# A change to a kernel

A Trainium2 kernel in Tile. Each change is traced through the code before it is run; then its result is given, and at the end why.

## The inputs

From the reference program:

~~~python
D_MODEL = 1024
BATCH = 1
SEQ = 512
DEPTH = 1
CHUNK = 64
D_CONV = 1024
CONV_WIDTH = 3
HEAD_DIM = 64
N_HEADS = 16
D_ATT = N_HEADS * HEAD_DIM
Q_BLOCK = 128
N_GROUPS = 4
EXPERTS_PER_GROUP = 8
N_EXPERTS = N_GROUPS * EXPERTS_PER_GROUP
TOP_K = 2
D_EXPERT = 512
MOE_BLOCK = 256
EPS = 1e-6
SPLITS = (D_CONV, D_CONV, D_CONV, D_ATT, D_ATT, D_ATT, N_HEADS, D_MODEL, D_MODEL)
D_IN_PROJ = sum(SPLITS)
kernel_name = "hybrid_conv_fox_hiermoe_block"
_drawn_inputs = setup_inputs
def setup_inputs(seed: int = 0) -> dict:
    key = jax.random.key(seed)
    ks = jax.random.split(key, 20)
    f32 = jnp.float32
    nrm = lambda k, shape, fan: jax.random.normal(k, shape, f32) * (fan ** -0.5)
    return {
        "x": jax.random.normal(ks[0], (BATCH, SEQ, D_MODEL), f32),
        "norm_mix_g": 1.0 + 0.02 * jax.random.normal(ks[1], (D_MODEL,), f32),
        "w_in": nrm(ks[2], (D_MODEL, D_IN_PROJ), D_MODEL),
        "conv_w": nrm(ks[3], (CONV_WIDTH, D_CONV), CONV_WIDTH),
        "conv_b": 0.01 * jax.random.normal(ks[4], (D_CONV,), f32),
        "b_forget": jax.random.uniform(ks[5], (N_HEADS,), f32, 1.0, 6.0),
        "w_conv_out": nrm(ks[6], (D_CONV, D_MODEL), D_CONV),
        "w_att_out": nrm(ks[7], (D_ATT, D_MODEL), D_ATT),
        "w_out": nrm(ks[8], (D_MODEL, D_MODEL), D_MODEL),
        "norm_ffn_g": 1.0 + 0.02 * jax.random.normal(ks[9], (D_MODEL,), f32),
        "w_router_group": nrm(ks[10], (D_MODEL, N_GROUPS), D_MODEL),
        "w_router_expert": nrm(ks[11], (N_GROUPS, D_MODEL, EXPERTS_PER_GROUP), D_MODEL),
        "w_e_gate": nrm(ks[12], (N_EXPERTS, D_MODEL, D_EXPERT), D_MODEL),
        "w_e_up": nrm(ks[13], (N_EXPERTS, D_MODEL, D_EXPERT), D_MODEL),
        "w_e_down": nrm(ks[14], (N_EXPERTS, D_EXPERT, D_MODEL), D_EXPERT),
        "norm_final_g": 1.0 + 0.02 * jax.random.normal(ks[15], (D_MODEL,), f32),
    }
def setup_inputs(seed=0):
    import zlib
    import numpy as np
    out = dict(_drawn_inputs(seed))
    spreads = {}
    factors = {'conv_b': 4.929, 'norm_final_g': 2.864}
    for name, (base, spread) in spreads.items():
        noise = np.random.default_rng([zlib.crc32(name.encode()), seed]).standard_normal(out[name].shape)
        drawn = base * np.exp(spread * noise) if base else spread * noise
        out[name] = __import__('jax').numpy.asarray(drawn.astype(out[name].dtype))
    for name, factor in factors.items():
        out[name] = (out[name] * factor).astype(out[name].dtype)
    return out
~~~

## The kernel

This version passes the check below. Parts that the changes do not touch are left out, as marked.

~~~python
import math
from contextlib import ExitStack
from itertools import islice
import numpy as np
import concourse.bass as bass
import concourse.bacc as _bacc
import concourse.tile as _tile
from concourse import bass_utils, mybir
from concourse.masks import make_identity
from concourse._compat import with_exitstack
F32 = mybir.dt.float32
F32R = mybir.dt.float32r
BF = mybir.dt.bfloat16
I32 = mybir.dt.int32
U32 = mybir.dt.uint32
AF = mybir.ActivationFunctionType
ALU = mybir.AluOpType
AX = mybir.AxisListType
PSUM = bass.MemoryType.PSUM
DRAM = bass.MemoryType.DRAM
P = 128
T = 512
D = 1024
NK = D // P
NTB = T // P
NH = 16
DH = 64
EPS = 1e-6
CW = 256
NEG = -1e30
BIG = 1 << 16
NB_B = 6
NHALF, XHALF = 5, 1
GRP = 3
GROUPS = [2] + [3] * 10
ORDER = [p + 16 * j for p in range(16) for j in range(2)]
COL_B, COL_C, COL_U = 0, 1024, 2048
COL_Q, COL_K, COL_V = 3072, 4096, 5120
COL_F, COL_GC, COL_GA = 6144, 6160, 7184
@with_exitstack
def block_kernel(ctx, tc, x, norm_mix_g, w_in, conv_w, conv_b, b_forget, w_conv_out,
# ... lines 42 to 46 left out
    const = ctx.enter_context(tc.tile_pool(name="const", bufs=1))
    dram = ctx.enter_context(tc.tile_pool(name="dram", bufs=1, space=DRAM))
    identf = const.tile([P, P], F32, name="identf")
    make_identity(nc, identf)
    identb = const.tile([P, P], BF, name="identb")
    nc.vector.tensor_copy(identb, identf)
    maskb = const.tile([P, P], BF, name="maskb")
# ... lines 54 to 56 left out
    eps_t = const.tile([P, 1], F32, name="eps_t")
    nc.vector.memset(eps_t, EPS)
    wrm = const.tile([P, P], BF, name="wrm")
    nc.vector.memset(wrm, 0.0)
    def warm(ps, n, rhs=None):
        if rhs is None:
            ps, rhs = ps.rearrange("p (a b) -> p a b", b=P), wrm.unsqueeze(1).to_broadcast([P, T // P, P])
        for _ in range(n):
            nc.tensor.matmul(ps, wrm, rhs, start=True, stop=True)
    wraw = ctx.enter_context(tc.tile_pool(name="wraw", bufs=2))
    whl = ctx.enter_context(tc.tile_pool(name="whl", bufs=NHALF))
    ph1 = ExitStack()
    hpool = ph1.enter_context(tc.tile_pool(name="hpool", bufs=1))
    psp = ph1.enter_context(tc.tile_pool(name="psp", bufs=2, space=PSUM))
    def split(src, hi, lo, eng=nc.vector):
        nc.scalar.activation(hi, src, AF.Copy)
        eng.tensor_sub(lo, src, hi.bitcast(F32))
    HK = NK // 2
    def half(name, pool=whl):
        return (pool.tile([P, HK * CW], F32R, tag="whi", name=f"whi_{name}"),
                pool.tile([P, HK * CW], F32R, tag="wlo", name=f"wlo_{name}"))
    def load_w(src, name):
        return split_w(load_raw(src, name), name)
    def load_raw(src, name):
        raw = wraw.tile([P, NK, CW], F32, tag="wraw", name=f"raw_{name}")
        nc.sync.dma_start(raw, src.rearrange("(k p) f -> p k f", p=P))
        return raw
    def split_w(raw, name):
        res = ([], [])
        for i in range(2):
            hl = [t.rearrange("p (k f) -> p k f", k=HK) for t in half(f"{name}_{i}")]
            split(raw[:, i * HK:(i + 1) * HK], hl[0], hl[1])
            for r, t in zip(res, hl):
                r.append(t)
        return res
    def blk(t, k, sl):
        return t[k // HK][:, k % HK, sl] if isinstance(t, list) else t[:, k, sl]
    def mm3(ps, lhs, rhs, lsl, rsl, mid=None):
        i = 0
        for k in range(NK):
            if k == HK and mid:
                mid()
            for a, b in ((0, 0), (0, 1), (1, 0)):
                nc.tensor.matmul(ps, blk(lhs[a], k, lsl), blk(rhs[b], k, rsl),
                                 start=i == 0, stop=i == 3 * NK - 1)
                i += 1
    hT = (hpool.tile([P, NK, T], F32R, name="hT_hi"), hpool.tile([P, NK, T], F32R, name="hT_lo"))
    def rsqrt_steps(pairs, pool):
        cs = []
        for i, (dst, ss) in enumerate(pairs):
            v, vh, y, t = (pool.tile([P, ss.shape[1]], F32, tag=f"rs_{c}{i}", name=f"rs_{c}{i}") for c in "vhyt")
# ... lines 108 to 129 left out
    def rsqrt(pairs, pool):
        for _ in rsqrt_steps(pairs, pool):
            pass
    attx = ExitStack()
    att = attx.enter_context(tc.tile_pool(name="att", bufs=2, side="right"))
    ps_s = attx.enter_context(tc.tile_pool(name="ps_s", bufs=2, space=PSUM))
    ps_t = attx.enter_context(tc.tile_pool(name="ps_t", bufs=2, space=PSUM))
    ps_o = attx.enter_context(tc.tile_pool(name="ps_o", bufs=2, space=PSUM))
    def pt_tile(a, i):
        return att.tile([P, 1408], F32R, tag=f"PT{a}{i}", name=f"PT{a}{i}", bufs=1)
    def p_tile(name):
        return att.tile([P, 1280], F32, tag="P", name=name)
    vv = {}
    def v_tiles(g):
        for j in range(2):
            vv[2 * g + j] = att.tile([P, NTB, 2, 2, DH], F32R, tag="v", name=f"v{2 * g + j}", bufs=3)
    def v_out(g, t0, ps):
        n = ps.shape[1]
        for j in range(2):
            hi, lo = (vv[2 * g + j][:, t0:t0 + n, :, a] for a in range(2))
            pj = ps[:, :, j * P:(j + 1) * P].rearrange("p t (r d) -> p t r d", r=2)
            nc.scalar.activation(hi, pj, AF.Copy)
            nc.vector.tensor_sub(lo, pj, hi.bitcast(F32))
    qk = {}
    def qk_mm(nm, pair, w, early=False):
        ps = (ps_o if early else psp).tile([P, T], F32, tag="o" if early else "proj", name=f"ps{nm}{pair}")
        j = pair % 2
        mm3(ps, w, hT, slice(j * P, (j + 1) * P), slice(0, T))
        return ps
    def qk_out(nm, pair, ps):
        if nm == "q":
            sc = 1.0 / math.sqrt(DH)
            qs = att.tile([P, 2, T], F32R, tag="q", name=f"q{pair}", bufs=3)
        else:
            kh = att.tile([P, 2, T], F32R, tag="khi", name=f"khi{pair}", bufs=3)
            kl = att.tile([P, T], F32R, tag="klo", name=f"klo{pair}", bufs=3)
# ... lines 166 to 176 left out
    def proj_qk(g):
        for nm, c0 in (("q", COL_Q), ("k", COL_K)):
            w = load_w(w_in[:, c0 + g * CW:c0 + (g + 1) * CW], f"{nm}{g}")
            for pair in (2 * g, 2 * g + 1):
                qk_out(nm, pair, qk_mm(nm, pair, w))
                yield
    NV = 4 * NK
    cols = const.tile([P, NV], F32, name="cols")
    ncd = dram.tile([NH, T], F32, name="ncd")
    with tc.tile_pool(name="s0", bufs=2) as s0:
        xs = [s0.tile([P, D], F32, name=f"xt{tb}", bufs=1) for tb in range(NTB)]
        gmix = s0.tile([P, D], F32, name="gmix", bufs=1)
        vrow = s0.tile([NV, P], F32, name="vrow", bufs=1)
        bfb = s0.tile([P, NH], F32, name="bfb", bufs=1)
        fz = s0.tile([P, NTB, NH], F32, name="fz", bufs=1)
        VW = CW + NH
        with tc.manual_schedule():
            nc.sync.dma_start(xs[0], x[0:P])
            nc.scalar.dma_start(gmix, norm_mix_g.rearrange("(o d) -> o d", o=1).to_broadcast([P, D]))
            sq0 = s0.tile([P, 1], F32, name="sq0", bufs=1)
# ... lines 197 to 216 left out
            ss = [s0.tile([P, 1], F32, name=f"ss{tb}", bufs=1) for tb in range(NTB)]
            rstd = [s0.tile([P, 1], F32, name=f"rstd{tb}", bufs=1) for tb in range(NTB)]
            psv = {}
            def square(tb):
                sq = s0.tile([P, D], F32, tag="sq", name="sq", bufs=1)
                nc.scalar.activation(sq, xs[tb], AF.Square, accum_out=ss[tb])
            def factors(*tbs):
                return rsqrt_steps([(rstd[tb], ss[tb]) for tb in tbs], s0)
            pts = {}
            def scale_x(tb, h):
                hs = slice(h * T, (h + 1) * T)
                nc.vector.scalar_tensor_tensor(xs[tb][:, hs], xs[tb][:, hs], rstd[tb], gmix[:, hs],
                                               op0=ALU.mult, op1=ALU.mult)
            def transp_x(tb):
                for k4 in range(2):
                    pt = ps_t.tile([P, 4, P], F32, tag="t", name="pt")
                    for k in range(4):
                        kk = 4 * k4 + k
                        nc.tensor.transpose(pt[:, k], xs[tb][:, kk * P:(kk + 1) * P], identf)
                    pts[k4] = pt
            def split_x(tb, k4):
                ks, ts_ = slice(4 * k4, 4 * k4 + 4), slice(tb * P, (tb + 1) * P)
                nc.scalar.activation(hT[0][:, ks, ts_], pts[k4], AF.Copy)
                nc.vector.tensor_sub(hT[1][:, ks, ts_], pts[k4], hT[0][:, ks, ts_].bitcast(F32))
            def lo_v(i):
                for eng, ks in ((nc.vector, slice(0, 2)), (nc.gpsimd, slice(2, 4))):
                    eng.tensor_sub(vw[1][i][:, ks], raws[i][:, ks], vw[0][i][:, ks].bitcast(F32))
            def v_mm(tb, i):
                if i == 0:
                    psv[tb] = (psp if tb % 2 else ps_o).tile([P, 1, VW], F32, tag="proj" if tb % 2 else "o",
                                                             name=f"psv{tb}")
                for a, b in ((0, 0), (1, 0), (0, 1)):
                    for k in range(i * HK, (i + 1) * HK):
                        nc.tensor.matmul(psv[tb][:, 0], blk(hT[a], k, slice(tb * P, (tb + 1) * P)),
                                         blk(vw[b], k, slice(0, VW)),
                                         start=k == 0 and a == b, stop=k == NK - 1 and b == 1)
            def v_end(tb):
                v_out(0, tb, psv[tb])
                nc.vector.tensor_add(fz[:, tb], psv[tb][:, 0, CW:VW], bfb)
            warm(ps_o.tile([P, T], F32, tag="o", name="pwarm0"), 20)
# ... lines 257 to 310 left out
            pv = ps_s.tile([P, T], F32, tag="s", name="pv")
# ... lines 312 to 315 left out
            az, e, e2, s, s2, acc = (s0.tile([P, NTB, NH], F32, name=f"f_{c}", bufs=1)
# ... lines 317 to 332 left out
            pf = ps_t.tile([NH, T], F32, tag="t", name="pf")
            for tb in range(NTB):
                nc.tensor.transpose(pf[:, tb * P:(tb + 1) * P], acc[:, tb], identf)
            zero = s0.tile([NH, T], F32, name="zero", bufs=1)
            nc.gpsimd.memset(zero, 0.0)
            ncum = s0.tile([NH, T], F32, name="ncum", bufs=1)
# ... lines 339 to 343 left out
    opool = ph1.enter_context(tc.tile_pool(name="opool", bufs=1))
    NSG = 3
    sgp = opool.tile([P, NSG, T], F32, name="sgp")
    def gate_units():
        for fb in range(NSG):
            if fb % 2 == 0:
                w = load_w(w_in[:, COL_GA + fb * P:COL_GA + fb * P + CW], f"ga{fb}")
            ps = psp.tile([P, T], F32, tag="proj", name=f"pga{fb}")
            mm3(ps, w, hT, slice((fb % 2) * P, (fb % 2 + 1) * P), slice(0, T))
            nc.scalar.activation(sgp[:, fb], ps, AF.Sigmoid)
            yield
    oT = (opool.tile([P, NK, T], F32R, tag="ohi", name="oT_hi"),
          opool.tile([P, NK, T], F32R, tag="olo", name="oT_lo"))
    PT_OFF = (0, 512, 896, 1152)
    PT_Q0 = (0, 128, 256, 256)
    P_OFF = (0, 128, 384, 768)
    with attx:
# ... lines 361 to 366 left out
        def proj_v(g):
            w = load_w(w_in[:, COL_V + g * CW:COL_V + (g + 1) * CW], f"v{g}")
            v_tiles(g)
            for t2 in range(2):
                ps = psp.tile([P, 2, CW], F32, tag="proj", name=f"psv{g}_{t2}")
                for j in range(2):
                    tb = 2 * t2 + j
                    mm3(ps[:, j], hT, w, slice(tb * P, (tb + 1) * P), slice(0, CW))
                v_out(g, 2 * t2, ps)
                yield
        def gen_units():
            for g in range(1, 4):
                gen = proj_qk(g)
                yield from islice(gen, 3)
                yield from proj_v(g)
                yield from gen
            yield from gate_units()
        st = {}
        def scores(h):
# ... lines 386 to 388 left out
            nct = att.tile([P, T], F32, tag="nct", name=f"nct{h}")
            nc.scalar.dma_start(nct, ncd[h:h + 1].to_broadcast([P, T]))
            Pt = p_tile(f"P{h}")
            mx = att.tile([P, NTB], F32, tag="mx", name=f"mx{h}")
            sm = att.tile([P, NTB], F32, tag="sm", name=f"sm{h}")
            for qb in range(NTB):
                kw = (qb + 1) * P
                n = max(kw, 256)
                ps = ps_s.tile([P, T], F32, tag="s", name=f"s{h}_{qb}")
# ... lines 398 to 415 left out
        def transp(h):
            Pt = st.pop(h)
            PT = PTs[h % 2]
            for kb in range(NTB):
                ps = ps_t.tile([P, T], F32, tag="t", name=f"t{h}_{kb}")
                n = (NTB - kb) * P
                for qb in range(kb, NTB):
                    nc.tensor.transpose(ps[:, (qb - kb) * P:(qb - kb + 1) * P],
                                        Pt[:, P_OFF[qb] + kb * P:P_OFF[qb] + (kb + 1) * P], identf)
                o = PT_OFF[kb] + (P if kb == 3 else 0)
                nc.scalar.activation(PT[0][:, o:o + n], ps[:, :n], AF.Copy)
                nc.vector.tensor_sub(PT[1][:, o:o + n], ps[:, :n], PT[0][:, o:o + n].bitcast(F32))
        def pvmm(h):
            pair, r = h // 2, (h % 2) * DH
            v = vv[pair]
            PT = PTs[h % 2]
            po = ps_o.tile([P, T], F32, tag="o", name=f"o{h}")
# ... lines 433 to 440 left out
            of = att.tile([P, T], F32, tag="of", name=f"of{h}", bufs=1)
# ... lines 442 to 447 left out
        def run_units(upto):
            nonlocal done
            while done < upto:
                next(units)
                done += 1
        NU = 18 + NSG
# ... lines 454 to 464 left out
    x2p = ctx.enter_context(tc.tile_pool(name="x2p", bufs=1, side="right"))
    rt = ctx.enter_context(tc.tile_pool(name="rt", bufs=1, side="right"))
    h2d = dram.tile([T, D], F32, name="h2d")
    iot512 = rt.tile([P, T], F32, name="iot512")
    iotf = iot512[:, 0:P]
    me8s = rt.tile([P, NTB, 8], F32, name="me8s")
    exs = rt.tile([P, NTB, 5], F32, name="exs")
    cnt = rt.tile([P, 32], F32, name="cnt")
    cmi = rt.tile([P, 1], I32, name="cmi")
    M12s = rt.tile([P, NTB, 2, 32], BF, name="M12s")
    A12 = rt.tile([P, NTB, 2, DH], BF, name="A12")
    rks = rt.tile([P, NTB, 2], F32, name="rks")
    rs2 = rt.tile([P, NTB], F32, name="rs2")
    gfd = rt.tile([P, 32], F32, name="gfd")
    gidx = rt.tile([P, 16], I32, name="gidx")
    xos = ExitStack()
    ps_a = xos.enter_context(tc.tile_pool(name="ps_a", bufs=2, space=PSUM, side="right"))
    mgs = ExitStack()
    mga = mgs.enter_context(tc.tile_pool(name="mga", bufs=1, side="right"))
    if True:
        mT = (mga.tile([P, NK, T], F32R, name="mT_hi"), mga.tile([P, NK, T], F32R, name="mT_lo"))
        with tc.tile_pool(name="mg", bufs=2, side="right") as mg, \
                tc.tile_pool(name="ps_m", bufs=4, space=PSUM) as ps_m:
            ioti = mg.tile([P, T], I32, tag="sg", name="ioti")
            nc.gpsimd.iota(ioti, pattern=[[1, T]], base=0, channel_multiplier=0)
            nc.vector.tensor_copy(iot512, ioti)
            m = x2p.tile([P, NK, T], F32, name="m")
            x2 = m.rearrange("p (b k) t -> p b (k t)", b=NTB)
            def gated(w_src, src, col, last):
                for c in range(D // CW):
# ... lines 495 to 502 left out
                    for j in range(2):
                        fb = 2 * c + j
                        sl = slice(j * P, (j + 1) * P)
                        if last or fb >= NSG:
                            pg = ps_m.tile([P, T], F32, tag="m", name=f"pg{col}_{fb}")
                            mm3(pg, wg, hT, sl, slice(0, T))
                            sg = mg.tile([P, T], F32, tag="sg", name=f"sg{col}_{fb}")
# ... lines 510 to 512 left out
                        py = ps_m.tile([P, T], F32, tag="m", name=f"py{col}_{fb}")
# ... lines 514 to 523 left out
            tT = (opool.tile([P, NK, T], F32R, tag="ohi", name="tT_hi"),
                  opool.tile([P, NK, T], F32R, tag="olo", name="tT_lo"))
            for c in range(D // CW):
                pcs = {}
                for nm, col in (("c", COL_C), ("u", COL_U), ("b", COL_B)):
                    w = load_w(w_in[:, col + c * CW:col + (c + 1) * CW], f"{nm}{c}")
                    for j in range(2):
                        fb = 2 * c + j
                        ps = ps_m.tile([P, T], F32, tag="m", name=f"p{nm}{fb}")
                        mm3(ps, w, hT, slice(j * P, (j + 1) * P), slice(0, T))
                        if nm == "c":
                            cs = mg.tile([P, T], F32, tag="cs", name=f"cs{fb}")
                            nc.scalar.activation(cs, ps, AF.Copy)
                            pcs[j] = cs
                        elif nm == "u":
                            zz = mg.tile([P, T + 2], F32, tag="zz", name=f"zz{fb}")
                            nc.vector.memset(zz[:, 0:2], 0.0)
                            nc.vector.tensor_mul(zz[:, 2:], ps, pcs[j])
                            acc = mg.tile([P, T], F32, tag="acc", name=f"acc{fb}")
# ... lines 543 to 545 left out
                            for i in (1, 2):
                                nc.vector.scalar_tensor_tensor(acc, zz[:, i:i + T], cw[i], acc,
                                                               op0=ALU.mult, op1=ALU.add)
                            pcs[j] = acc
                        else:
# ... lines 551 to 555 left out
        wrawb = ctx.enter_context(tc.tile_pool(name="wrawb", bufs=NB_B))
        whx = ctx.enter_context(tc.tile_pool(name="whx", bufs=XHALF))
        xtp = ctx.enter_context(tc.tile_pool(name="xtp", bufs=1))
# ... lines 559 to 561 left out
        def chunk_ap(part, n, i):
            e = ORDER[n]
            src = w_e_down[e, i * CW:(i + 1) * CW] if part == "d" else \
                (w_e_gate if part == "g" else w_e_up)[e, i * T:(i + 1) * T]
            return src.rearrange("(k p) f -> p k f", p=P)
        def chunk(part, n, i, raw=None, eng=nc.sync):
            if raw is None:
                c = nchunk[0]
                nchunk[0] += 1
                pool = early[c] if c < len(early) else late[(c - len(early)) % len(late)]
                name = f"raw_{part}{ORDER[n]}_{i}"
                raw = (moa.tile([P, NK * CW], F32, tag="X", name=name, bufs=1) if pool is None else
                       pool.tile([P, NK * CW], F32, tag="wraw", name=name))
            src = chunk_ap(part, n, i)
            v = raw.rearrange("p (k f) -> p k f", k=src.shape[1])
            eng.dma_start(v, src)
            return v
        def use_order():
            yield ("g", 0, 0)
            for n in range(33):
                if n < 32:
                    yield ("g", n, 1)
                for part in "ud" if n == 31 else "du":
                    for i in range(2):
                        if part == "d" and n > 0:
                            yield (part, n - 1, i)
                        if part == "u" and n < 32:
                            yield (part, n, i)
                if n + 1 < 32:
                    yield ("g", n + 1, 0)
        uses, loaded = list(use_order()), {}
        held = [("u", 0, 1), ("d", 0, 0), ("d", 0, 1)]
        loads = [u for u in uses if u not in held]
        def prefetch(n, eng=nc.sync):
            for _ in range(n):
                u = loads.pop(0)
                loaded[u] = chunk(*u, eng=eng)
        def load_held(us, eng=nc.sync, parts=range(2)):
            for u in us:
                if u[0] == "u":
                    loaded[u] = chunk(*u, raw=moa.tile([P, NK * CW], F32, tag="XT", name="raw_u"))
                    continue
                if u not in loaded:
                    loaded[u] = [moa.tile([P, D], F32, tag="Y", name=f"yraw{i}") if u[2] == 0 else
                                 xtp.tile([P, D], F32, tag=f"xt{i + 2}", name=f"xraw{i}") for i in range(2)]
                for i in parts:
                    eng.dma_start(loaded[u][i], chunk_ap(*u)[:, i])
        def take():
            u = uses.pop(0)
            while u not in loaded:
                prefetch(1)
            return loaded.pop(u)
        def rows(raws):
            return [raw[i] if isinstance(raw, list) else raw[:, i] for raw in raws for i in range(2)]
        nhalf = [0]
        def split_hi(raw, i, name):
            pool = whl if nhalf[0] % (NHALF + XHALF) != 1 else whx
            nhalf[0] += 1
            hl = [t.rearrange("p (k f) -> p k f", k=2) for t in half(f"{name}_{i}", pool)]
            nc.scalar.activation(hl[0], raw[:, 2 * i:2 * i + 2], AF.Copy)
            return hl
        def split_lo(raw, i, hl, eng=nc.vector):
            eng.tensor_sub(hl[1], raw[:, 2 * i:2 * i + 2], hl[0].bitcast(F32))
            return hl
        def split_half(raw, i, name, early=False):
            return split_lo(raw, i, split_hi(raw, i, name), nc.gpsimd if early else nc.vector)
        rx = xos.enter_context(tc.tile_pool(name="rx", bufs=1))
        xo_ = xos.enter_context(tc.tile_pool(name="xo", bufs=2))
        ps_b = xos.enter_context(tc.tile_pool(name="ps_b", bufs=2, space=PSUM))
        ps_c = xos.enter_context(tc.tile_pool(name="ps_c", bufs=2, space=PSUM))
        if True:
            gffn = rx.tile([P, D], F32, name="gffn")
            nc.sync.dma_start(gffn, norm_ffn_g.rearrange("(o d) -> o d", o=1).to_broadcast([P, D]))
            wr = rx.tile([P, NK, 40], F32, name="wr")
            nc.vector.memset(wr[:, :, 36:40], 0.0)
            gcol = rx.tile([P, NK], F32, name="gcol")
# ... lines 638 to 643 left out
            vhl = rx.tile([P, NTB, 2], F32, name="vhl")
            onesb = rx.tile([P, P], BF, name="onesb")
            nc.vector.memset(onesb, 1.0)
            trib = rx.tile([P, P], BF, name="trib")
            nc.gpsimd.affine_select(out=trib, in_=onesb, pattern=[[1, P]], compare_op=ALU.is_gt,
                                    fill=0.0, base=0, channel_multiplier=-1)
            gl = rx.tile([P, NTB, 5], F32, name="gl")
            sst = rx.tile([P, NTB, 4], F32, name="sst")
            pads = rx.tile([P, 40], BF, name="pads")
            nc.vector.memset(pads[:, 0:36], 0.0)
            nc.vector.memset(pads[:, 36:40], NEG / P)
            vf = rx.tile([DH, 32], F32, name="vf")
            vi = rx.tile([P, NTB], I32, name="vi")
            nc.gpsimd.iota(vi, pattern=[[P, NTB]], base=0, channel_multiplier=1)
            vs = rx.tile([P, 2, NTB], I32, name="vs")
# ... lines 659 to 663 left out
            NCH = D // CW
            x2T = [xtp.tile([P, 2, T], F32, tag=f"xt{c}", name=f"x2T{c}") for c in range(NCH)]
            def x2_block(c, tb, w, mid=None):
                cs = slice(c * CW, (c + 1) * CW)
                ps = ps_a.tile([P, CW], F32, tag="a", name=f"px{c}_{tb}")
                mm3(ps, mT, w, slice(tb * P, (tb + 1) * P), slice(0, CW), mid)
                nc.vector.tensor_add(x2[:, tb, cs], ps, x2[:, tb, cs])
                sq = xo_.tile([P, CW], F32, tag="sq", name="sq2")
                nc.scalar.activation(sq, x2[:, tb, cs], AF.Square, accum_out=sst[:, tb, c:c + 1])
            def x2_transp(c, tb):
                pt = ps_b.tile([P, 2, P], F32, tag="b", name="pt2")
                for k in range(2):
                    nc.tensor.transpose(pt[:, k], x2[:, tb, c * CW + k * P:c * CW + (k + 1) * P], identf)
                nc.scalar.activation(x2T[c][:, :, tb * P:(tb + 1) * P], pt, AF.Copy)
            def gain_rows(tb, c0, c1):
                eng = nc.gpsimd if tb >= 2 else nc.vector
                eng.tensor_mul(h2s[tb][:, c0:c1], x2[:, tb, c0:c1], gffn[:, c0:c1])
            def store_rows(tb):
                (nc.sync if tb == NTB - 1 else nc.scalar).dma_start(h2d[tb * P:(tb + 1) * P], h2s[tb])
            def norm_steps():
                ss = xo_.tile([P, NTB], F32, name="ss2", bufs=1)
                nc.vector.reduce_sum(ss, sst, axis=AX.X)
                yield
                yield from rsqrt_steps([(rs2, ss)], xo_)
            def exps():
                for tb in range(NTB):
                    nc.scalar.activation(exs[:, tb], gl[:, tb], AF.Exp, scale=rs2[:, tb:tb + 1])
            xgs = []
            pslot = ps_c.tile([DH, 64], F32, tag="slot", name="pslot", bufs=1)
            pls = {}
            def logits(tb, k0, k1):
                if tb not in pls:
                    pls[tb] = ps_c.tile([P, 40], F32, tag="pl", name=f"pl{tb}")
                if k0 == 0:
                    nc.tensor.matmul(pls[tb], onesb, pads, start=True, stop=False)
                for k in range(k0, k1):
                    nc.tensor.matmul(pls[tb], x2T[k // 2][:, k % 2, tb * P:(tb + 1) * P], wr[:, k],
                                     start=False, stop=k == NK - 1)
            def route_steps(tb):
                def small(shape, name, dt=F32):
                    return xo_.tile([P] + shape, dt, tag=name, name=f"{name}{tb}", bufs=2)
# ... lines 705 to 723 left out
                pr = ps_b.tile([P, 32], F32, tag="b", name=f"pr{tb}")
# ... lines 725 to 729 left out
                B = small([2, 2, 32], "B", BF)
# ... lines 731 to 744 left out
            def upto(gen, mark=None):
                for m in gen:
                    if mark is not None and m == mark:
                        return
            def weave(gen, mark, other):
                for m in gen:
                    if isinstance(m, str) and m == mark:
                        return
                    next(other, None)
            def load_o(c):
                return c, load_w(w_out[:, c * CW:(c + 1) * CW], f"o{c}")
            def block(o, tb):
                x2_block(o[0], tb, o[1])
# ... lines 758 to 767 left out
            def h2_tile(tb):
                h2s[tb] = xo_.tile([P, D], F32, tag="h2", name="h2")
# ... lines 770 to 780 left out
        with tc.manual_schedule():
            r = {}
            def mid0():
                x2_transp(3, 1)
                logits(0, 0, NK)
                r[0] = route_steps(0)
                upto(r[0], "rank")
# ... lines 788 to 790 left out
            def mid1():
                x2_transp(2, 2)
                upto(r[0], "slot")
                logits(1, 0, NK)
                r[1] = route_steps(1)
                upto(r[1], "rank")
# ... lines 797 to 799 left out
            def mid2():
                x2_transp(3, 2)
                upto(r[0])
                upto(r[1], "slot")
# ... lines 804 to 809 left out
            def mid3():
                x2_transp(2, 3)
                upto(r[1])
            x2_block(3, 3, o3[1], mid3)
            mgs.close()
            moa = ctx.enter_context(tc.tile_pool(name="moa", bufs=2, side="right"))
# ... lines 816 to 828 left out
            for i in range(2):
                xg = xtp.tile([P, D], F32, tag=f"xt{i}", name=f"xg{i}")
# ... lines 831 to 844 left out
            pc = ps_b.tile([P, 32], F32, tag="b", name="pc")
# ... lines 846 to 850 left out
            cmx = xo_.tile([P, 1], F32, name="cmx", bufs=1)
# ... lines 852 to 854 left out
    mo = ctx.enter_context(tc.tile_pool(name="mo", bufs=2, side="right"))
    ps_x = ctx.enter_context(tc.tile_pool(name="ps_x", bufs=2, space=PSUM))
    ps_g = ctx.enter_context(tc.tile_pool(name="ps_g", bufs=2, space=PSUM))
    ps_y = ctx.enter_context(tc.tile_pool(name="ps_y", bufs=2, space=PSUM))
    ps_k = ctx.enter_context(tc.tile_pool(name="ps_k", bufs=2, space=PSUM))
    XTs = {}
    def gather(p):
        nc.gpsimd.indirect_dma_start(
            out=xgs[p % 2], out_offset=None, in_=h2d,
            in_offset=bass.IndirectOffsetOnAxis(ap=gidx[:, p:p + 1], axis=0),
            bounds_check=T - 1, oob_is_err=False)
    def make_xT(p):
        XT = moa.tile([P, NK, 2, P], F32R, tag="XT", name=f"XT{p}")
        for k4 in range(2):
            pt = ps_x.tile([P, 4, 2, DH], F32, tag="x", name=f"pxt{p}_{k4}")
            for k in range(4):
                kk = 4 * k4 + k
                nc.tensor.transpose(pt[:, k], xgs[p % 2][:, kk * P:(kk + 1) * P], identf)
            s = slice(4 * k4, 4 * k4 + 4)
            nc.scalar.activation(XT[:, s, :, 0:DH], pt, AF.Copy)
            nc.vector.tensor_sub(XT[:, s, :, DH:P], pt, XT[:, s, :, 0:DH].bitcast(F32))
        XTs[p] = XT
    wsl = rt.tile([DH, 32], F32, name="wsl")
    rsl = rt.tile([DH, 32], F32, name="rsl")
    rsd = dram.tile([T, 1], F32, name="rsd")
    wts = rt.tile([P, 2, NTB], F32, name="wts")
    wtd = dram.tile([2 * T, 1], F32, name="wtd")
    def token_weights():
        sg = rt.tile([P, NTB], F32, name="sg")
        nc.vector.reduce_sum(sg, exs[:, :, 0:4], axis=AX.X)
        nc.vector.scalar_tensor_tensor(sg, exs[:, :, 4], 1.0, sg, op0=ALU.add, op1=ALU.mult)
        nc.vector.reciprocal(wts[:, 0], sg)
        nc.vector.tensor_mul(wts[:, 1], wts[:, 0], exs[:, :, 4])
    def slot_parts():
        w6 = mo.tile([P, 2, 3, 2, NTB], BF, name="w6", bufs=1)
        r = mo.tile([P, 2, 2, NTB], F32, name="wr_", bufs=1)
# ... lines 891 to 898 left out
        for tb in range(NTB):
            for c in range(2):
                B6 = mo.tile([P, 6, 32], BF, tag="B6", name="B6", bufs=2 * NTB)
# ... lines 902 to 905 left out
    def slot_mm(B6s):
        pw = ps_y.tile([DH, 192], F32, tag="y", name="pw")
        for i, (a, b) in enumerate(B6s):
            nc.tensor.matmul(pw, a, b, start=i == 0, stop=i == len(B6s) - 1)
        return pw
    def slot_weights_sum(pw):
        pw = pw.rearrange("p (a b e) -> p a b e", a=2, b=3)
        ws_ = mo.tile([DH, 2, 32], F32, name="ws_", bufs=1)
        nc.vector.tensor_copy(ws_, pw[:, :, 0])
        for i in (1, 2):
            nc.vector.tensor_add(ws_, ws_, pw[:, :, i])
        nc.vector.tensor_copy(rsl, ws_[:, 1])
        nc.vector.tensor_mul(wsl, ws_[:, 0], ws_[:, 1])
    ny = [0]
    def y_tile(name):
        i = ny[0] % (GRP + 2)
        ny[0] += 1
        if i == 0:
            return mo.tile([P, D], F32R, tag="Y", name=name, bufs=1)
        if i < 3:
            return xtp.tile([P, D], F32R, tag=f"xt{i + 1}", name=name)
        return moa.tile([P, D], F32R, tag="Y", name=name)
    def up_mm(ps, hl, i, XT, j):
        for k in range(2):
            for n in range(2):
                nc.tensor.matmul(ps, XT[:, 2 * i + k, j], hl[n][:, k],
                                 start=i == 0 and k == 0 and n == 0, stop=i == 3 and k == 1 and n == 1)
    def split_down(name, pool=False):
        raw = take().rearrange("p k (n t) -> p (k n) t", n=2)
        return [split_half(raw, i, name, pool and i == 0) for i in range(2)]
    def fold(ps, name):
        t = mo.tile([DH, T], F32, tag="t" + name, name="t" + name, bufs=1)
        nc.scalar.activation(t, ps[DH:P], AF.Copy)
        nc.vector.tensor_add(t, t, ps[0:DH])
        return t
    def transpose_h(h):
        hTt = mo.tile([P, 4, DH], F32, tag="hTe", name="hTe")
        pt = ps_x.tile([P, 4, DH], F32, tag="x", name="pht")
        for f in range(4):
            nc.tensor.transpose(pt[:, f], h[:, f * P:(f + 1) * P], identf[:DH, :DH])
        nc.scalar.activation(hTt, pt, AF.Copy)
        return hTt
    def down_mm(hTt, raws, n, between=None):
        py = ps_y.tile([DH, T], F32, tag="y", name="py")
        for f in range(4):
            if f == 3 and between:
                between()
            nc.tensor.matmul(py, hTt[:, f], raws[f][:, n * T:(n + 1) * T],
                             start=f == 0, stop=f == 3)
        return py
    def rows_out(Y, py, n):
        ns = slice(n * T, (n + 1) * T)
        nc.scalar.activation(Y[0:DH, ns], py, AF.Copy)
        nc.vector.tensor_sub(Y[DH:P, ns], py, Y[0:DH, ns].bitcast(F32))
    def slot_map(e, eng=nc.vector):
        S = mo.tile([P, T], F32R, tag="S", name=f"S{e}", bufs=GRP + 2)
        eng.tensor_scalar(S, iot512, gfd[:, e:e + 1], None, op0=ALU.is_equal)
        return S
    def combine_unit(group, u, pool=None):
        tb, ns = u // 2, slice(u % 2 * T, (u % 2 + 1) * T)
        pool = pool or ps_k
        ps = pool.tile([P, T], F32, tag="k" if pool is ps_k else "g", name="pk")
        for i, (S, Y) in enumerate(group):
            nc.tensor.matmul(ps, S[:, tb * P:(tb + 1) * P], Y[:, ns],
                             start=i == 0, stop=i == len(group) - 1)
        nc.vector.tensor_add(x2[:, tb, ns], ps, x2[:, tb, ns])
    def load_gfin():
        gfin = xtp.tile([P, D], F32, tag="xt0", name="gfin")
        nc.gpsimd.dma_start(gfin, norm_final_g.rearrange("(o d) -> o d", o=1).to_broadcast([P, D]))
        return gfin
    ovs = dram.tile([1024, 1], I32, name="ovs")
    eidd = dram.tile([16, 1], I32, name="eidd")
    def ov_tables():
        def tiny(name, shape, dt=F32):
            return mo.tile(shape, dt, name=name, bufs=1)
# ... lines 981 to 984 left out
        nc.vector.tensor_scalar(xt, cnt, float(DH), None, op0=ALU.is_gt)
# ... lines 986 to 1007 left out
        for tb in range(NTB):
# ... lines 1009 to 1012 left out
        nc.vector.tensor_scalar(lo, rks, float(DH), float(BIG), op0=ALU.is_lt, op1=ALU.mult)
# ... lines 1014 to 1018 left out
        for tb in range(NTB):
# ... lines 1020 to 1024 left out
    def ov_loop(novi):
# ... lines 1026 to 1029 left out
        ta, tb, *raws = [wrawb.tile([P, NK * CW], F32, tag="wraw", name=f"raw_o{i}") for i in range(4)]
        with tc.For_i(0, nov, 1) as o:
            def tiny(name, dt=F32):
                return mo.tile([DH, 1], dt, name="o_" + name, bufs=1)
            si = tiny("si", I32)
            nc.gpsimd.dma_start(si, ovs[bass.ds(o * DH, DH)])
            ei = mo.tile([1, 1], I32, name="o_ei", bufs=1)
# ... lines 1037 to 1039 left out
            nc.vector.tensor_copy(sff, si)
            nc.vector.tensor_scalar(gff, sff, float(T), -float(T), op0=ALU.is_ge, op1=ALU.mult)
            nc.vector.tensor_add(gff, gff, sff)
            nc.vector.tensor_copy(gii, gff)
            nc.vector.memset(wo, 0.0)
            nc.vector.memset(ro, 0.0)
            xo, yo = ta[:DH, 0:D], ta[:DH, D:2 * D]
            nc.vector.memset(xo, 0.0)
            nc.gpsimd.indirect_dma_start(
                out=xo, out_offset=None, in_=h2d, in_offset=bass.IndirectOffsetOnAxis(ap=gii[:, 0:1], axis=0),
                bounds_check=T - 1, oob_is_err=False)
            nc.gpsimd.indirect_dma_start(
                out=wo, out_offset=None, in_=wtd, in_offset=bass.IndirectOffsetOnAxis(ap=si[:, 0:1], axis=0),
                bounds_check=2 * T - 1, oob_is_err=False)
            nc.gpsimd.indirect_dma_start(
                out=ro, out_offset=None, in_=rsd, in_offset=bass.IndirectOffsetOnAxis(ap=gii[:, 0:1], axis=0),
                bounds_check=T - 1, oob_is_err=False)
            So = tb[:DH, 0:T]
            nc.vector.tensor_scalar(So, iot512[:DH], gff, None, op0=ALU.is_equal)
            xT = tb[:, T:2 * T].rearrange("p (k r) -> p k r", k=NK)
            for k4 in range(2):
                pt = ps_x.tile([P, 4, DH], F32, tag="x", name="pto")
                for k in range(4):
                    nc.tensor.transpose(pt[:, k], xo[:, (4 * k4 + k) * P:(4 * k4 + k + 1) * P], identf[:DH, :DH])
                nc.vector.tensor_copy(xT[:, 4 * k4:4 * k4 + 4], pt)
            def wload(src, i):
                raw = raws[i]
                h = src.shape[1] // 2
                v = raw.rearrange("p (k f) -> p k f", k=h // P)
                nc.sync.dma_start(v, src[bass.ds(er, 1), i * h:(i + 1) * h].rearrange("o (k p) f -> p (o k) f", p=P))
                return v
            gu = []
            for src in (w_e_gate, w_e_up):
                ps = ps_g.tile([P, T], F32, tag="g", name="pso")
                for i in range(2):
                    w = wload(src, i)
                    for k in range(4):
                        nc.tensor.matmul(ps[:DH], xT[:, 4 * i + k], w[:, k],
                                         start=i == 0 and k == 0, stop=i == 1 and k == 3)
                i = 2 if src is w_e_gate else 3
                t = tb[:DH, i * T:(i + 1) * T]
                nc.scalar.activation(t, ps[:DH], AF.Silu if src is w_e_gate else AF.Copy, scale=ro)
                gu.append(t)
            nc.vector.tensor_mul(gu[1], gu[1], gu[0])
            hTo = transpose_h(gu[1])
            wd = rows([wload(w_e_down, 0), wload(w_e_down, 1)])
            for n in range(2):
                py = down_mm(hTo, wd, n)
                nc.scalar.activation(yo[:, n * T:(n + 1) * T], py, AF.Copy, scale=wo)
            for i in range(NTB):
                for n in range(2):
                    ns = slice(n * T, (n + 1) * T)
                    ps = ps_k.tile([P, T], F32, tag="k", name="pko")
                    nc.tensor.matmul(ps, So[:, i * P:(i + 1) * P], yo[:, ns], start=True, stop=True)
                    nc.vector.tensor_add(x2[:, i, ns], ps, x2[:, i, ns])
    with tc.manual_schedule():
        gather(0)
# ... lines 1097 to 1101 left out
        tw = mo.tile([P, 1], F32, name="tw", bufs=1)
        nc.scalar.activation(tw, eps_t, AF.Silu)
        warm(ps_k.tile([P, T], F32, tag="k", name="pwarm"), 12,
# ... lines 1105 to 1115 left out
        prev = None
        group, full, units = [], None, []
        sizes = GROUPS[::-1]
        for n, e in enumerate(ORDER):
            j, p = n % 2, n // 2
            XT = XTs[p]
            quota = -(-len(units) // max(1, sizes[-1] - 1 - len(group))) if full else 0
            def some_units(k):
                nonlocal quota
                for _ in range(min(k, quota)):
                    combine_unit(full, units.pop(0))
                    quota -= 1
            pg = ps_g.tile([P, T], F32, tag="g", name=f"pg{e}")
# ... lines 1129 to 1147 left out
            if 0 < n < 31:
                ep = prev[0]
                Y = y_tile(f"Y{ep}")
# ... lines 1151 to 1157 left out
            if n == 0:
                raw = take()
                gs = [split_half(raw, i, f"g{ORDER[1]}a") for i in range(2)]
            a = fold(pg, "a")
            nc.scalar.activation(a, a, AF.Silu, scale=rsl[:, e:e + 1])
            some_units(1)
            if 0 < n < 31:
                py = down_mm(hTt, raws, 1)
                S = slot_map(ep)
# ... lines 1167 to 1172 left out
            if 0 < n < 31:
                raw = take()
                gs = [split_half(raw, i, f"g{ORDER[n + 1]}a") for i in range(2)]
            pu = ps_g.tile([P, T], F32, tag="g", name=f"pu{e}")
            for i in range(4):
# ... lines 1178 to 1180 left out
            if n == 31:
                raws = rows([take(), take()])
                Y = y_tile("Yk")
# ... lines 1184 to 1186 left out
            nc.vector.scalar_tensor_tensor(u, u, wsl[:, e:e + 1], a, op0=ALU.mult, op1=ALU.mult)
            some_units(8)
            if 0 < n < 31:
                group.append((S, Y))
                if len(group) == sizes[-1]:
                    assert not units
                    full, group, units = group, [], list(range(2 * NTB))
                    sizes.pop()
            last, prev = prev, (e, u)
        gfin = load_gfin()
        S, Sl = slot_map(last[0], nc.gpsimd), slot_map(prev[0], nc.gpsimd)
        ws += split_down("dl1", True)
        hl = mo.tile([P, 4, 2, DH], F32R, tag="S", name="hl", bufs=GRP + 2)
        pt = ps_x.tile([P, 4, DH], F32, tag="x", name="phl")
        def transp_l():
            for f in range(4):
                nc.tensor.transpose(pt[:, f], prev[1][:, f * P:(f + 1) * P], identf[:DH, :DH])
        py1 = down_mm(hTt, raws, 1, transp_l)
        nc.scalar.activation(hl[:, :, 0], pt, AF.Copy)
        nc.vector.tensor_sub(hl[:, :, 1], pt, hl[:, :, 0].bitcast(F32))
        rows_out(Y, py, 0)
        rows_out(Y, py1, 1)
        nc.scalar.activation(tw, eps_t, AF.Sqrt)
        group.append((S, Y))
        Y = y_tile("Yl")
        def down_l(n):
            py = (ps_y if n else ps_x).tile([P, T], F32, tag="y" if n else "x", name="pyl")
            for f in range(4):
                for b in range(2):
                    nc.tensor.matmul(py, hl[:, f].rearrange("p a d -> p (a d)"), ws[f][b][:, n],
                                     start=f == 0 and b == 0, stop=f == 3 and b == 1)
            return py
        def rows_l(py, n):
            ns = slice(n * T, (n + 1) * T)
            t = mo.tile([P, T], F32, tag="S", name="tl", bufs=GRP + 2)
            nc.scalar.activation(Y[0:DH, ns], py[0:DH], AF.Copy)
            nc.vector.tensor_sub(t[DH:P], py[0:DH], Y[0:DH, ns].bitcast(F32))
            nc.vector.tensor_add(Y[DH:P, ns], t[DH:P], py[DH:P])
        group.append((Sl, Y))
        assert not units
        os_ = [moa.tile([P, 2, D], F32, tag="XT", name=f"fo{i}") for i in range(2)]
        os_ = [o[:, i] for o in os_ for i in range(2)]
        ss = mo.tile([P, NTB, 2], F32, name="fin_ss", bufs=1)
        v, vh, rt_, y, t, r = (mo.tile([P, NTB], F32, name=f"fin_{c}", bufs=1)
                               for c in ("v", "vh", "rt", "y", "t", "r"))
        nadd = [0]
        def add(tb, h):
            hs = slice(h * T, (h + 1) * T)
            nadd[0] += 1
            combine_unit(group, 2 * tb + h, (ps_k, ps_g)[nadd[0] % 2])
            jk = mo.tile([P, T], F32, tag="S", name="jk", bufs=GRP + 2)
            nc.scalar.activation(jk, x2[:, tb, hs], AF.Square, scale=1.0 / 32, accum_out=ss[:, tb, h:h + 1])
# ... lines 1239 to 1251 left out
        def gain(tb, h):
            hs = slice(h * T, (h + 1) * T)
            nc.gpsimd.tensor_mul(os_[tb][:, hs], x2[:, tb, hs], gfin[:, hs])
        def store(tb, hs=slice(0, D)):
            nc.sync.dma_start(out[tb * P:(tb + 1) * P, hs], os_[tb][:, hs])
# ... lines 1257 to 1292 left out
    with tc.If(cmv > DH):
        ov_loop(ov_tables())
        for tb in range(NTB):
            jk = moa.tile([P, D], F32, tag="Y", name="o_jk")
            so = mo.tile([P, 1], F32, tag="o_so", name="o_so")
            nc.scalar.activation(jk, x2[:, tb], AF.Square, accum_out=so)
            rsqrt([(rs2[:, tb:tb + 1], so)], mo)
            ot = moa.tile([P, D], F32, tag="Y", name="o_out")
            nc.vector.scalar_tensor_tensor(ot, x2[:, tb], rs2[:, tb:tb + 1], gfin, op0=ALU.mult, op1=ALU.mult)
            nc.sync.dma_start(out[tb * P:(tb + 1) * P], ot)
_INS = ["x", "norm_mix_g", "w_in", "conv_w", "conv_b", "b_forget", "w_conv_out", "w_att_out", "w_out",
        "norm_ffn_g", "w_router_group", "w_router_expert", "w_e_gate", "w_e_up", "w_e_down",
        "norm_final_g"]
_OUTS = [((1, 512, 1024), "float32")]
def kernel(**inputs):
# ... lines 1308 to 1314 left out
    for name in _INS:
        a = _np.ascontiguousarray(inputs[name])
        arrays[f"in_{name}_dram"] = a
        args.append(nc.dram_tensor(f"in_{name}_dram", a.shape, _mybir.dt.from_np(a.dtype), kind="ExternalInput").ap())
    for i, (shape, dtype) in enumerate(_OUTS):
        dt = _mybir.dt.from_np(_np.dtype(dtype))
        args.append(nc.dram_tensor(f"out_{i}_dram", shape, dt, kind="ExternalOutput").ap())
# ... lines 1322 to 1326 left out
~~~

## The check

Each version is built for the chip and then run in the instruction-level simulator with its race detector on. The run must end, and the outputs must be finite and agree with the reference within bounds. A version can fail by a data race, a semaphore race, a deadlock, NaN or inf, wrong values, a read of memory that it has not written, or a refusal by the build. The simulator fills memory that was never written with NaN and refuses most reads of bytes that still belong to an earlier tile. Tile gives a tile its slot at its first write; tiles of one tag take their slots in the order in which the code first writes them, while other ready work may be reordered; a deadlock over slots is found when the kernel is built.

## Change 1, to the kernel above

~~~diff
--- before.py
+++ after.py
@@ -560,10 +560,8 @@
         late = [None] + [wrawb] * (NB_B - 1) + [wraw] * 2 + [wrawb]
         nchunk = [0]
         def chunk_ap(part, n, i):
-            e = ORDER[n]
-            src = w_e_down[e, i * CW:(i + 1) * CW] if part == "d" else \
-                (w_e_gate if part == "g" else w_e_up)[e, i * T:(i + 1) * T]
-            return src.rearrange("(k p) f -> p k f", p=P)
+            src = w_e_down if part == "d" else w_e_gate if part == "g" else w_e_up
+            return src[ORDER[n]].rearrange("(p i k) f -> i p k f", p=P, i=2)[i]
         def chunk(part, n, i, raw=None, eng=nc.sync):
             if raw is None:
                 c = nchunk[0]
@@ -677,7 +675,9 @@
                 nc.scalar.activation(x2T[c][:, :, tb * P:(tb + 1) * P], pt, AF.Copy)
             def gain_rows(tb, c0, c1):
                 eng = nc.gpsimd if tb >= 2 else nc.vector
-                eng.tensor_mul(h2s[tb][:, c0:c1], x2[:, tb, c0:c1], gffn[:, c0:c1])
+                to = h2s[tb].rearrange("t (k p) -> t p k", p=P)[:, c0 // NK:c1 // NK]
+                eng.tensor_mul(to, *(a.rearrange("t (p k) -> t p k", k=NK)
+                                     for a in (x2[:, tb, c0:c1], gffn[:, c0:c1])))
             def store_rows(tb):
                 (nc.sync if tb == NTB - 1 else nc.scalar).dma_start(h2d[tb * P:(tb + 1) * P], h2s[tb])
             def norm_steps():
@@ -942,7 +942,7 @@
         hTt = mo.tile([P, 4, DH], F32, tag="hTe", name="hTe")
         pt = ps_x.tile([P, 4, DH], F32, tag="x", name="pht")
         for f in range(4):
-            nc.tensor.transpose(pt[:, f], h[:, f * P:(f + 1) * P], identf[:DH, :DH])
+            nc.tensor.transpose(pt[:, f], h.rearrange("t (p k) -> t k p", k=4)[:, f], identf[:DH, :DH])
         nc.scalar.activation(hTt, pt, AF.Copy)
         return hTt
     def down_mm(hTt, raws, n, between=None):
@@ -1066,7 +1066,8 @@
                 raw = raws[i]
                 h = src.shape[1] // 2
                 v = raw.rearrange("p (k f) -> p k f", k=h // P)
-                nc.sync.dma_start(v, src[bass.ds(er, 1), i * h:(i + 1) * h].rearrange("o (k p) f -> p (o k) f", p=P))
+                nc.sync.dma_start(v, src.rearrange("e (p i k) f -> e i p k f", p=P, i=2)[bass.ds(er, 1), i]
+                                  .rearrange("o p k f -> p (o k) f"))
                 return v
             gu = []
             for src in (w_e_gate, w_e_up):
@@ -1200,7 +1201,7 @@
         pt = ps_x.tile([P, 4, DH], F32, tag="x", name="phl")
         def transp_l():
             for f in range(4):
-                nc.tensor.transpose(pt[:, f], prev[1][:, f * P:(f + 1) * P], identf[:DH, :DH])
+                nc.tensor.transpose(pt[:, f], prev[1].rearrange("t (p k) -> t k p", k=4)[:, f], identf[:DH, :DH])
         py1 = down_mm(hTt, raws, 1, transp_l)
         nc.scalar.activation(hl[:, :, 0], pt, AF.Copy)
         nc.vector.tensor_sub(hl[:, :, 1], pt, hl[:, :, 0].bitcast(F32))
~~~

### Trace

1. The diff, hunk by hunk.
 - `chunk_ap`: the DRAM source of expert weight chunks. It is now `"(p i k) f -> i p k f"` indexed by `i`, where it was a contiguous row range split `(k p)`. Destinations and tags (`wraw`, `X`, `XT`, `Y`, `xt2`, `xt3`) keep their names.
 - `gain_rows`: the same product on the same engines, written through a permuted view of `h2s[tb]` and read through `(p k)` views.
 - `transpose_h`: the SBUF operand of four PE transposes becomes a view with step 4.
 - `wload` in `ov_loop`: the same row permutation, with the register-held expert.
 - `transp_l`: the same step-4 view for the last expert.
 No semaphore, pool, tag or PSUM tile is added or removed.

2. Gate and up row mapping. One expert's source is [1024, 512], so with p=128 and i=2, k is 4. Row p·8 + i·4 + k goes to partition p, block k of chunk i. With kk = 4i + k, block kk on partition p holds feature 8p + kk. First trip: i=0, k=0, p=0 gives row 0, and p=127 gives 1016. Middle: i=0, k=3, p=64 gives 515. Last: i=1, k=3, p=127 gives 1023. All 1024 rows appear once.

3. Does the activation side use the same mapping? `make_xT` transposes `xgs[p % 2][:, kk * P:(kk + 1) * P]`, so h2d column kk·128 + p must hold feature 8p + kk. In `gain_rows`, `rearrange("t (k p) -> t p k", p=P)` on 1024 columns gives k=8, and `to[t, p, k]` is column 128k + p. The inputs, viewed `"t (p k) -> t p k", k=NK`, give feature c0 + 8p' + k. The output slice starts at c0 // 8, so p = c0/8 + p', and feature 8p + k lands in column 128k + p. For c0=512, c1=1024, output p runs 64..127 and input p' runs 0..63; both shapes are [128, 64, 8]. `gffn` is indexed by the unpermuted feature, as it must be, and goes through the same view as `x2`. The two sides agree.

4. Are c0 and c1 multiples of 8, and is all of `h2s` written? The callers of `gain_rows` are left out. Over the old column ranges the new writes are a bijection onto (k, p) pairs when the limits divide by 8. An odd range would break the view's shape. The printed column chunks are `CW` (256) and `T` (512), both divisible by 8.

5. Race question: two column ranges of one `h2s[tb]` now interleave. Can that put two engines on the same bytes? `eng = nc.gpsimd if tb >= 2 else nc.vector` depends only on tb, so both ranges of one tile use one engine, and their addresses stay disjoint. `store_rows` reads the whole tile, so Tile makes it wait for every writer. The output strides are free-dimension steps of 1 and 128 elements, and dim 0 remains the partition. The Trainium skill page on SBUF requires just that: partitions from dim 0 and later dims inside the row. Column 128·7 + 127 = 1023 is the end of the row. All three operands are F32 in SBUF, legal on GpSimd and VectorE.

6. Does anyone else read `h2d` or `h2s` in the old order? Printed readers of h2d are `gather` and the indirect gather into `xo`. Routing takes `x2T`, transposed straight from `x2`, with `wr`; it never sees `h2s`. The final output and `combine_unit` use `x2` in plain order. Routing therefore keeps its bits.

7. Shape use downstream. For g and u, `src.shape[1]` is 4 and `raw.rearrange("p (k f) -> p k f", k=4)` has f = 2048/4 = 512, matching the source [128, 4, 512]. `split_half` takes blocks 2i..2i+1, and `up_mm` pairs `XT[:, 2 * i + k, j]` with `hl[n][:, k]` for i = 0..3, so chunk 1's first block meets XT block 4. In `load_held` the up chunk passes through `chunk` with 2048 columns, the same bytes as before.

8. Down rows. The source is [512, 1024], so k=2 and row 4p + 2i + k sits in block f = 2i + k. `load_held` takes `chunk_ap(*u)[:, i]`, a [128, 1024] slice with k = i, and `rows` lists chunk 0 k 0, k 1, then chunk 1 k 0, k 1, that is f = 0..3. `transpose_h` takes `"t (p k) -> t k p", k=4` at f, which is column 4p + f. `down_mm` pairs `hTt[:, f]` with `raws[f]`. First: f=0, p=0 is row 0. Last: f=3, p=127 is row 511 on both sides.

9. Legality of the step-4 PE operand. It is [64, 128] at step 4 of F32; the last element is column 3 + 4·127 = 511, inside the 512 columns. The output `pt[:, f]` is still [128, 64] and contiguous in PSUM, and the identity slice is still 64 by 64. The SBUF page's limits (element-aligned start, a step fitting 16 bits) hold: the start is 4f bytes and the step is 4. The price is cacheline speed only. `h` is a tile from `fold` or the slice `tb[:DH, ...]`; both are two-dimensional, and tiles elsewhere take `.rearrange`.

10. The last two experts. `transp_l` views `prev[1]`, which by then is the n=31 pair from `last, prev = prev, (e, u)`. `hl[:, f]` holds columns 4p + f. `split_down` reshapes [p, 2, 1024] into (k n) blocks; half i is k = i with both n, so `ws[f]` is f = 2·chunk + i, and `ws[f][b][:, n]` matches. The n=30 expert goes through `hTt` and `rows([take(), take()])`. The lines that create its `hTt` are unseen, but only one printed helper builds such a tile.

11. Overflow path. `xo` holds permuted columns, and `xT[:, kk]` comes from block kk, hence feature 8p + kk. `wload` yields "e i p k f"; `[bass.ds(er, 1), i]` leaves [1, p, k, f], and `"o p k f -> p (o k) f"` merges a size-1 dim, a merge that was already there. k is 4 for gate/up and h // P = 512 // 128 = 4; for down it is 2 and 256 // 128 = 2. `hTo` comes from `transpose_h`, and `rows` gives f order. The computation of `er` is partly left out and is not altered.

12. DMA side. Each partition now reads adjacent rows: 4·512·4 = 8 KiB for gate/up, 2·1024·4 = 8 KiB for a whole down chunk. Dim 0 on the SBUF side is still 128 partitions, so descriptors get fewer, far from 65,535 per engine. Completion and tile waits attach to the same tiles as before.

13. Weighing. Both contractions (1024 features, 512 hidden) are permuted identically on both operands in the main, final and overflow paths; sums change only in addition order. The riskiest new access is the permuted write in `gain_rows`, closed by `[:, c0 // NK:c1 // NK]` against the `(p k)` input views. What remains open is the unseen column limits and the builder's handling of a strided transpose operand; no printed line makes either fail. The forecast is a pass.

Verdict before the run: it passes the check (chance of passing: 90 in 100).

### Result

The version passed the check. It also gave the right result on a Trainium2 chip.

## Why change 1 passed

A near version was refused by the build:

~~~text
ValueError: Not enough space for pool "mo" with 27.25 kb per partition, max_allocated=0 in MemoryType.SB. There was 26 kb per partition left
  Pool allocated at kernel.py:855
  line 1330, in kernel: block_kernel(tc, *args)
~~~

From that version to this one:

~~~diff
--- before.py
+++ after.py
@@ -939,11 +939,9 @@
         nc.vector.tensor_add(t, t, ps[0:DH])
         return t
-    def hidden_out(out, op, *ins):
-        op(out.rearrange("t (k p) -> t p k", p=P), *(a.rearrange("t (p k) -> t p k", k=4) for a in ins))
     def transpose_h(h):
         hTt = mo.tile([P, 4, DH], F32, tag="hTe", name="hTe")
         pt = ps_x.tile([P, 4, DH], F32, tag="x", name="pht")
         for f in range(4):
-            nc.tensor.transpose(pt[:, f], h[:, f * P:(f + 1) * P], identf[:DH, :DH])
+            nc.tensor.transpose(pt[:, f], h.rearrange("t (p k) -> t k p", k=4)[:, f], identf[:DH, :DH])
         nc.scalar.activation(hTt, pt, AF.Copy)
         return hTt
@@ -1084,7 +1082,6 @@
                 nc.scalar.activation(t, ps[:DH], AF.Silu if src is w_e_gate else AF.Copy, scale=ro)
                 gu.append(t)
-            ho = xo[:, 0:T]
-            hidden_out(ho, nc.vector.tensor_mul, gu[1], gu[0])
-            hTo = transpose_h(ho)
+            nc.vector.tensor_mul(gu[1], gu[1], gu[0])
+            hTo = transpose_h(gu[1])
             wd = rows([wload(w_e_down, 0), wload(w_e_down, 1)])
             for n in range(2):
@@ -1189,8 +1186,5 @@
                 ws = split_down("dl0")
             u = fold(pu, "u")
-            hu = mo.tile([DH, T], F32, tag="hu", name="hu", bufs=1)
-            hidden_out(hu, lambda o, *ins: nc.vector.scalar_tensor_tensor(
-                o, ins[0], wsl[:, e:e + 1], ins[1], op0=ALU.mult, op1=ALU.mult), u, a)
-            u = hu
+            nc.vector.scalar_tensor_tensor(u, u, wsl[:, e:e + 1], a, op0=ALU.mult, op1=ALU.mult)
             some_units(8)
             if 0 < n < 31:
@@ -1208,5 +1202,5 @@
         def transp_l():
             for f in range(4):
-                nc.tensor.transpose(pt[:, f], prev[1][:, f * P:(f + 1) * P], identf[:DH, :DH])
+                nc.tensor.transpose(pt[:, f], prev[1].rearrange("t (p k) -> t k p", k=4)[:, f], identf[:DH, :DH])
         py1 = down_mm(hTt, raws, 1, transp_l)
         nc.scalar.activation(hl[:, :, 0], pt, AF.Copy)
~~~

The change reorders the 512 hidden units so that block f on partition p holds row 4p + f of the down weights. The transposed activations must use the same order, and that reorder had little SBUF to spend. It is done in the operand of the PE transpose: `h.rearrange("t (p k) -> t k p", k=4)[:, f]`, and likewise in `transp_l`. The view reads columns 4p + f, at most 3 + 4·127 = 511, inside the row, and `u` is still overwritten in place.

The near version permuted on the write instead: `hidden_out` filled a new tile, `hu = mo.tile([DH, T], F32, tag="hu", name="hu", bufs=1)`. That is 512·4 = 2048 bytes per partition, reserved whatever the number of partitions. The message gives 27.25 kb wanted by `mo` against 26 kb left. Without `hu` the pool needs 25.25 kb, which leaves 0.75 kb. Its overflow path reused `xo[:, 0:T]` and added no tile.

The deciding rule, from the message, is that a pool must fit in the space left on each partition. The feature side agrees too: `gain_rows` puts feature 8p + k in column 128k + p, and `chunk_ap` puts row 8p + kk in block kk.

The trace in hindsight. The forecast was right. Steps 8 and 9 decided it: `raws[f]` and the step-4 transpose operand both give row 4p + f, and the view stays inside 512 columns. Steps 2 and 3 close the feature side, 8p + kk on both operands. Step 1's "No semaphore, pool, tag or PSUM tile is added or removed" is the space argument, though the 0.75 kb margin could not be formed from the printed lines.

Step 4 rested on the left-out callers of `gain_rows`, step 10 on the unseen lines that make `hTt`, and step 11 on the partly hidden `er`. The result settles the column limits and the builder's acceptance of the strided transpose operand. Whether the check's inputs entered the overflow loop is not shown.

To carry over. When a contraction index is permuted, check that both operands of every matmul use the same order, and whether the permutation is a view or a new tile. In a nearly full SBUF, a [64, 512] F32 tile costs 2 KiB on every partition.
